# Block of recurrent, convolutional and gated branches with a routed expert layer

A Trainium2 kernel in raw Bass, and a series of changes to it. Each change is traced through the code, then its result is given.

The kernel projects 512 tokens, runs recurrent, convolution and gating branches, merges them, and then sends each token to its top 2 of 32 experts. The expert part runs in passes of 64 token slots: GpSimd gathers and scatters rows by index, the tensor engine does the expert matmuls and transposes, and ScalarE and VectorE apply the activations and the last normalisation. SyncE streams weights into four sets of six chunks. Each engine runs its own instruction list, and named semaphores order the engines, mostly with counts that grow by a fixed amount per pass. In the last normalisation, `finish(p)` leaves half-row statistics in `ln_mv`, and the tensor engine combines them into `pair` during the following pass, or after the last one.

## The inputs

The reference program's inputs, by name, type and shape:

~~~text
x: float32 [1, 512, 1024]
w_in_first: float32 [1024, 5792]
w_in_rest: float32 [0, 1024, 5824]
rwkv_mu: float32 [1, 1696]
rwkv_mu_vres: float32 [0, 32]
rwkv_w0: float32 [1, 512]
rwkv_w_up: float32 [1, 32, 512]
rwkv_a0: float32 [1, 512]
rwkv_a_up: float32 [1, 32, 512]
rwkv_g_up: float32 [1, 96, 512]
rwkv_v0: float32 [0, 512]
rwkv_v_up: float32 [0, 32, 512]
rwkv_k_k: float32 [1, 512]
rwkv_k_a: float32 [1, 512]
rwkv_r_k: float32 [1, 8, 64]
rwkv_gn_g: float32 [1, 512]
rwkv_gn_b: float32 [1, 512]
rwkv_w_o: float32 [1, 512, 1024]
sgu_ln_g: float32 [1, 256]
sgu_ln_b: float32 [1, 256]
sgu_w: float32 [1, 4, 128, 128]
sgu_b: float32 [1, 4, 128]
sgu_w_o: float32 [1, 256, 1024]
conv_dw: float32 [1, 31, 256]
conv_db: float32 [1, 256]
conv_ln_g: float32 [1, 256]
conv_ln_b: float32 [1, 256]
conv_w_o: float32 [1, 256, 1024]
w_out: float32 [1, 1024, 1024]
ln1_g: float32 [1, 1024]
ln1_b: float32 [1, 1024]
router_w: float32 [1024, 32]
router_b: float32 [32]
moe_w_gate: float32 [1, 32, 1024, 512]
moe_w_up: float32 [1, 32, 1024, 512]
moe_w_down: float32 [1, 32, 512, 1024]
ln2_g: float32 [1, 1024]
ln2_b: float32 [1, 1024]
~~~

## The kernel

This version passes the check below. Parts that the changes do not touch are left out, as marked.

~~~python
from contextlib import ExitStack
import numpy as np
import concourse.bass as bass
from concourse import mybir
F32 = mybir.dt.float32
I32 = mybir.dt.int32
U32 = mybir.dt.uint32
ALU = mybir.AluOpType
ACT = mybir.ActivationFunctionType
AX_X = mybir.AxisListType.X
ADD, SUB, MUL, MAX = ALU.add, ALU.subtract, ALU.mult, ALU.max
P = 128
T, D = 512, 1024
KT = D // P
TT = T // P
HD = 64
RW = 512
HP = RW // P
LORA_W, LORA_A, LORA_G = 32, 32, 96
SGU = 256
CONV, TAPS = 256, 31
OFF_WL = 3 * RW
OFF_GL = OFF_WL + LORA_W + LORA_A
OFF_SGU = OFF_GL + LORA_G
OFF_CONV = OFF_SGU + 2 * SGU
OFF_GATE = OFF_CONV + 2 * CONV
ALPHA = 2 ** 0.25
LN_EPS, GN_EPS = 1e-5, 64e-5
DECAY_SCALE = float(np.exp(-0.5))
N_EXP, GROUPS, TOPK, FE = 32, 4, 2, 512
PER_GROUP = N_EXP // GROUPS
SLOTS = 64
MORE = T * TOPK // SLOTS - 1
PASSES = N_EXP + MORE + 1
GU = KT * 2 * FE
WD = FE // P * D
CHUNK = 2 * 2 * FE
NCH = (GU + WD) // CHUNK
BIG = 1e30
MU, W0, A0, KK_, KA_, RK_, GNG, GNB, CDB, CLG, CLB, CDW = 0, 14, 18, 22, 26, 30, 34, 38, 42, 44, 46, 48
N_PAR = CDW + 2 * TAPS
CONSTS = {}
# ... lines 43 to 72 left out
TABLE = constant_table()
FILL = {"prep": 13, "turned": 2, "scores": 5, "solve": 1, "chain": 1, "y": 3, "var": 0}
EARLY_FILL = {"v_norm": 8, "conv_sum": 8, "conv_sq": 4, "conv_norm": 12}
CHUNKS = T // HD
GATE_TILES, EARLY = 3 * D // P, 4
PAIR_GATES = (GATE_TILES - EARLY) // HP
FILL["var"] = PAIR_GATES * KT - sum(v * {"chain": CHUNKS - 1, "solve": 5}.get(k, 1) for k, v in FILL.items())
assert FILL["var"] >= 0 and sum(EARLY_FILL.values()) == EARLY * KT and (GATE_TILES - EARLY) % HP == 0
def column_tiles():
    tiles = [(OFF_CONV + P * i, P) for i in range(4)]
    tiles += [(OFF_SGU + SGU + P * i, P) for i in range(2)]
    tiles += [(OFF_SGU + P * i, P) for i in range(2)]
    tiles += [(OFF_WL, LORA_W + LORA_A), (OFF_GL, LORA_G)]
    tiles += [(OFF_GATE + P * g, P) for g in range(EARLY)]
    g = EARLY
    for hp in range(HP):
        tiles += [(RW * n + P * hp, P) for n in range(3)]
        tiles += [(OFF_GATE + P * (g + i), P) for i in range(PAIR_GATES)]
        g += PAIR_GATES
    return tiles
TILES = column_tiles()
RING = 4
V_TILES = (4, 5)
def phase_after(tile):
    if tile < 4:
        return tile + 1
    if tile < 6:
        return 8
    return tile + 3
class Gates:
    def __init__(self):
        self.done = 0
    def step(self, n):
        first = self.done
        self.done += n
        return range(first, self.done)
def phase_of_gate(g):
    if g < EARLY:
        return 12 + g
    pair, n = divmod(g - EARLY, PAIR_GATES)
    return 12 + EARLY + (3 + PAIR_GATES) * pair + 3 + n
def program(nc, x_tok, xT, w_in, par, table, lora, rows, sgu_b, sgu_wT, w_o, w_out, router_w, zeros, w_gu, w_down, out):
    with ExitStack() as ctx:
        def sb(name, shape, dt=F32):
            return ctx.enter_context(nc.sbuf_tensor(name, shape, dt))
        def sem(name):
            return ctx.enter_context(nc.semaphore(name))
# ... lines 120 to 128 left out
        RAW = 2 * (T + 1) + 264
# ... lines 130 to 132 left out
        ARENA = 23100
# ... lines 134 to 136 left out
        proj = ctx.enter_context(nc.psum_tensor("proj", [P, 2, T], F32))
        bank = ctx.enter_context(nc.psum_tensor("bank", [P, 6, T], F32))
        def C(name):
            at, n = CONSTS[name]
            return const[:, at:at + n]
        def par_col(c):
            return par_sb[:, c:c + 1]
        CLG_S, GNG_S, EPS_CONV, EPS_GN, MU_LATE = N_PAR, N_PAR + 2, N_PAR + 6, N_PAR + 7, N_PAR + 8
        WL, HALF = (slice(0, LORA_W + LORA_A), slice(P // 2, P // 2 + LORA_W + LORA_A)), T // 2
        class Cut:
            def __init__(self, base):
                self.at = base
            def __call__(self, n, **split):
                v = arena[:, self.at:self.at + n]
                self.at += n
                assert self.at <= ARENA, self.at
                return v.rearrange(split["r"], **split["k"]) if split else v
# ... lines 154 to 156 left out
        PADDED = T + TAPS - 1
# ... lines 158 to 179 left out
        KS, VS = (slice(0, HD), slice(HD, P)), (slice(HD, P), slice(0, HD))
        def per_chunk(n):
            return cut(8 * n, r="p (h j n) -> p h j n", k=dict(h=2, j=TT))
        X0, Y0, Y1 = (per_chunk(P) for _ in range(3))
        V, AK = (per_chunk(HD) for _ in range(2))
        BR, KR = (per_chunk(P) for _ in range(2))
        L16, L16T, LX, ZT = (per_chunk(HD) for _ in range(4))
        E, ET = (arena[:, at:at + T].rearrange("p (h j n) -> p h j n", h=2, j=TT) for at in (8 * T, 10 * T))
# ... lines 188 to 201 left out
        SETS = 4
# ... lines 203 to 224 left out
        assert at == P + P // 2 and at + 2 * T <= TABLE.shape[1]
        place = {"late": 0, "raw": 0}
        def late(where, flat, n):
            at = place[where]
            place[where] += n
            return flat[:, at:at + n]
        rw_sb = late("late", late_sb, KT * N_EXP).rearrange("p (k e) -> p k e", k=KT)
        rb_sb = late("late", late_sb, N_EXP)
        scores = late("late", late_sb, TT * N_EXP).rearrange("p (c e) -> p c e", c=TT)
        sel = late("late", late_sb, TT * N_EXP).rearrange("p (c e) -> p c e", c=TT)
        top8 = late("late", late_sb, TT * GROUPS * 8).rearrange("p (n e) -> p n e", e=8)
        grp = late("late", late_sb, 3 * TT * GROUPS).rearrange("p (i n) -> p i n", i=3)
        hot = late("late", late_sb, TOPK * TT * N_EXP).rearrange("p (k c e) -> p k c e", k=TOPK, c=TT)
        slot_hot = late("late", late_sb, 8 * P).rearrange("p (n s) -> p n s", n=8)
        assert place["late"] <= 2 * RW + 2 * T
        gate_tab = late("raw", raw_flat, PASSES)
        idx_tab, up_tab, low_tab, idx_now, up_now, low_now, out_now, more_i, extra_i, first_i = (
            late("raw", raw_flat, n).bitcast(I32) for n in (PASSES, PASSES, PASSES, 1, 1, 1, 1, 1, N_EXP, N_EXP))
        warm = late("raw", raw_flat, 3)
        at = place["raw"]
        x2, x_half = raw_flat[:, at:at + T], raw_flat[:, at + T:at + 2 * T]
        assert at + 2 * T <= RAW
        chosen = late("raw", raw_flat, (TT + 1) * N_EXP).rearrange("p (c e) -> p c e", c=TT + 1)
        small = late("raw", raw_flat, 12 * TOPK * TT).rearrange("p (i n) -> p i n", i=12)
        count = late("raw", raw_flat, 6 * N_EXP).rearrange("p (i n) -> p i n", i=6)
        assert place["raw"] <= 2 * (T + 1)
        x1_dram = nc.dram_tensor("x1_rows", (T * 2, D // 2), F32).ap()
        y_dram = nc.dram_tensor("y_rows", (T * 2, D // 2), F32).ap()
        out_dram = out.rearrange("t (h d) -> (t h) d", h=2)
        s_x = [sem(f"xT_in{n}") for n in range(KT // 2)]
        s_const, s_par, s_small, s_lnrows, s_sgub = map(sem, ["const_in", "par_in", "sgu_par_in", "ln_rows_in", "sgu_bias_in"])
        s_win = [sem(f"ring_in{i}") for i in range(RING)]
        s_proj = sem("proj_done")
# ... lines 258 to 263 left out
        s_scaled = sem("gains_scaled")
        s_convacc, s_convsum, s_convsq, s_convvar, s_convn = map(sem, ["conv_acc", "conv_sum", "conv_sq", "conv_var", "conv_norm"])
        s_convout = sem("conv_out_ready")
        s_vln, s_mix, s_sguout = map(sem, ["v_normed", "mixed_in_psum", "sgu_out_ready"])
        s_early = sem("early_done")
        s_vstat, s_vroot, s_convroot = map(sem, ["v_variance", "v_deviation", "conv_deviation"])
        s_norm, s_yroot, s_lnvar, s_lnroot = map(sem, ["kk_norm", "y_deviation", "ln_variance", "ln_deviation"])
        s_lora_in = sem("lora_in")
        s_lora, s_th = sem("lora_shifted"), sem("lora_activated")
        s_z, s_iclr, s_decay = map(sem, ["z_in_psum", "iclr_ready", "decay_ready"])
        s_sq, s_ss, s_pr, s_bs, s_ch = map(sem, ["kk_squared", "kk_norm_psum", "rk_product", "bonus_psum", "channels_ready"])
        s_v = sem("v_ready")
        s_tr, s_tma, s_tmd = map(sem, ["turned", "turned_out_act", "turned_out_dve"])
        s_sc, s_scev = sem("scores_psum"), sem("scores_out")
        s_dm, s_da, s_dd = sem("solve_psum"), sem("solve_out_act"), sem("solve_out_dve")
        s_init, s_diag, s_out2 = sem("state_init"), sem("chunk_products_ready"), sem("output_maps_ready")
        s_zero, s_cumlog, s_cum = sem("zeros_set"), sem("decay_logs_summed"), sem("decay_products_ready")
        s_cm, s_ce = sem("chain_psum"), sem("chain_out")
        s_ymm, s_yc, s_var, s_out = map(sem, ["y_psum", "y_squared", "y_var", "pair_done"])
        s_wo = [sem(f"w_o_in{n}") for n in range(2)]
        s_wout, s_xtok = map(sem, ["w_out_in", "x_tok_in"])
        s_mm3, s_mread, s_m3, s_merged = map(sem, ["branches_psum", "branches_read", "products_ready", "merged_ready"])
        s_mx, s_pre = sem("mixed_psum"), sem("residual_added")
        s_x1, s_ost = sem("x1_ready"), sem("out_rows_stored")
        s_begun, s_more = map(sem, ["gathers_begun", "further_passes_ready"])
        s_first, s_lnback, s_base = map(sem, ["first_passes_ready", "ln2_rows_in", "half_rows_ready"])
        s_x1st, s_rw = sem("x1_stored"), sem("router_par_in")
        s_x1Tp, s_x1T, s_scp, s_score = map(sem, ["x1T_psum", "x1T_out", "scores_in_psum", "scores_ready"])
        s_chosen, s_rank, s_hot, s_tabp, s_tab, s_idxf = map(sem, ["chosen_ready", "rank_psum", "one_hots_ready", "table_psum", "tables_ready", "indices_float"])
        s_w = [[sem(f"w_in{b}_{c}") for c in range(NCH)] for b in range(SETS)]
        s_used = sem("w_used")
        s_idx, s_xe, s_xe0 = sem("index_ready"), sem("tokens_in"), sem("tokens_zeroed")
        s_low, s_up, s_outidx = sem("lower_index_ready"), sem("upper_index_ready"), sem("out_index_ready")
        s_xeTp, s_xeT, s_hp, s_silu, s_h, s_hTp, s_hT, s_yp, s_ye, s_yst, s_ylow = map(
            sem, ["xeT_psum", "xeT_out", "h_psum", "silu_ready", "h_ready", "hT_psum", "hT_out", "ye_psum", "ye_ready",
                  "lower_rows_stored", "lower_rows_in"])
        s_stat, s_pair, s_dev, s_root, s_x2 = map(sem, ["half_stats", "pair_stats_psum", "deviation_in", "deviation", "x2_ready"])
        s_norm2, s_y0 = sem("last_norm_steps"), sem("lower_rows_zeroed")
        block = ctx.enter_context(nc.Block())
        @block.sync
        def _(sp):
            wv = w_in.rearrange("(k p) c -> p k c", p=P)
            for k in range(0, KT, 2):
                sp.dma_start(xT_sb[:, k:k + 2, :], xT[:, k:k + 2, :]).then_inc(s_x[k // 2], 16)
                for n in range(2):
                    sp.dma_start(ring[:, n, k:k + 2, :], wv[:, k:k + 2, TILES[n][0]:TILES[n][0] + P]).then_inc(s_x[k // 2], 16)
            for n, (c0, w) in enumerate(TILES):
# ... lines 311 to 330 left out
            def chunk_src(e, c):
                n = c * CHUNK
                return w_gu[e, :, n:n + CHUNK] if n < GU else w_down[e, :, n - GU:n - GU + CHUNK]
            def load(b, c, e):
                sp.dma_start(w_chunk[b][c], chunk_src(e, c)).then_inc(s_w[b][c], 16)
# ... lines 336 to 360 left out
            for i, dst in ((0, y_e), (1, x2)):
                for h in range(2):
                    at = 2 * SGU + 2 * D + D * i + T * h
                    sp.dma_start(dst[SLOTS * h:SLOTS * h + SLOTS, :],
                                 rows[:, at:at + T].partition_broadcast(SLOTS).rearrange("p a d -> p (a d)")).then_inc(s_lnback, 16)
            def reload(e, b, used):
                for c in range(NCH):
                    sp.wait_ge(s_used, used + c + 2)
                    n = c * CHUNK
                    src = w_gu[bass.ds(e, 1), :, n:n + CHUNK] if n < GU else w_down[bass.ds(e, 1), :, n - GU:n - GU + CHUNK]
                    sp.dma_start(w_chunk[b][c], src.rearrange("a p n -> (a p) n")).then_inc(s_w[b][c], 16)
            with sp.Fori(1, N_EXP // SETS) as i:
                for b in range(SETS):
                    reload(sp.snap(i * SETS + b, min_val=0, max_val=N_EXP - 1), b, i * (SETS * NCH) + (b - SETS) * NCH)
        @block.gpsimd
        def _(pool):
# ... lines 377 to 382 left out
            pool.memset(conv_in[:, :, 0:TAPS - 1], 0.0).then_inc(s_pads, 1)
            pool.memset(raw[:, :, 0:1], 0.0).then_inc(s_pads, 1)
            pool.wait_ge(s_small, 32)
            pool.affine_select(out=sgu_w, in_=sgu_w, compare_op=ALU.is_ge, fill=0.0, base=0,
# ... lines 387 to 422 left out
            def gather(p):
                pool.tensor_copy(idx_now[:, 0:1], idx_tab[:, bass.ds(p, 1)]).then_inc(s_idx, 1)
                pool.wait_ge(s_idx, p + 1)
                pool.sem_inc(s_begun, 1)
                pool.indirect_dma_start(xe, None, x1_dram, bass.IndirectOffsetOnAxis(ap=idx_now[:, 0:1], axis=0),
                                        bounds_check=last_half_row, oob_is_err=False).then_inc(s_xe, 16)
            def next_tokens(p):
                pool.wait_ge(s_xe, p * 16 + 16)
                pool.wait_ge(s_xeTp, p + 1)
                pool.wait_ge(s_base, p + 1)
                gather(p + 1)
            def lower_rows(p, first=False):
                pool.tensor_copy(up_now[:, 0:1], up_tab[:, bass.ds(p, 1)]).then_inc(s_up, 1)
                pool.wait_ge(s_up, p + 1)
                if not first:
                    pool.wait_ge(s_yst, p * 16)
                pool.sem_inc(s_begun, 1)
                pool.indirect_dma_start(y_low, None, y_dram, bass.IndirectOffsetOnAxis(ap=up_now[:, 0:1], axis=0),
                                        bounds_check=last_half_row, oob_is_err=False).then_inc(s_ylow, 16)
            def scatter_lower(p):
                pool.tensor_copy(low_now[:, 0:1], low_tab[:, bass.ds(p, 1)]).then_inc(s_low, 1)
                pool.wait_ge(s_low, p + 1)
                pool.wait_ge(s_ye, p + 2)
                pool.sem_inc(s_begun, 1)
                pool.indirect_dma_start(y_dram, bass.IndirectOffsetOnAxis(ap=low_now[:, 0:1], axis=0), y_e, None,
                                        bounds_check=last_half_row, oob_is_err=False).then_inc(s_yst, 16)
            def scatter_out(p, first=False):
                if not first:
                    pool.wait_ge(s_ost, p * 16)
                pool.tensor_copy(out_now[:, 0:1], up_tab[:, bass.ds(p, 1)]).then_inc(s_outidx, 1)
                pool.wait_ge(s_outidx, p + 1)
                pool.wait_ge(s_x2, p + 1)
                pool.sem_inc(s_begun, 1)
                pool.indirect_dma_start(out_dram, bass.IndirectOffsetOnAxis(ap=out_now[:, 0:1], axis=0), x2, None,
                                        bounds_check=last_half_row, oob_is_err=False).then_inc(s_ost, 16)
            def one_pass(p, first=False):
                scatter_lower(p)
                next_tokens(p + 1)
                scatter_out(p, first)
                pool.wait_ge(s_ylow, p * 16 + 16)
                lower_rows(p + 1)
            gather(0)
            pool.wait_ge(s_more, 1)
            pool.memset(y_low, 0.0).then_inc(s_xe0, 1)
            next_tokens(0)
            pool.wait_ge(s_xe0, 2)
            pool.wait_ge(s_y0, 16 * (T // SLOTS))
            lower_rows(0, first=True)
            one_pass(0, first=True)
            with pool.Fori(1, N_EXP - 1) as i:
                one_pass(i)
            more = pool.value_load(more_i[0:1, 0:1], min_val=0, max_val=MORE)
            with pool.If(more > 0):
                with pool.Fori(0, more) as i:
                    one_pass(i + (N_EXP - 1))
            scatter_out(more + (N_EXP - 1))
            pool.wait_ge(s_ost, more * 16 + 16 * N_EXP)
            pool.wait_ge(s_yst, more * 16 + 16 * (N_EXP - 1))
            pool.wait_ge(s_ylow, more * 16 + 16 * N_EXP)
            pool.wait_ge(s_xe, more * 16 + 16 * (N_EXP + 1))
        @block.scalar
        def _(act):
            act.dma_start(par_sb[:, 0:N_PAR], par).then_inc(s_par, 16)
            act.dma_start(par_sb[WL[1], MU_LATE:MU_LATE + 2], par[WL[0], MU + 12:MU + 14]).then_inc(s_par, 16)
            state_ = {"phase": 0, "raw": 0, "seq": 0}
            def take(out, func, rows_=P, **kw):
                ph = state_["phase"]
                act.wait_ge(s_proj, ph + 1)
                n = SGU if 4 <= ph < 8 else T
                act.activation(out, proj[0:rows_, ph % 2, 0:n], func, **kw).then_inc(s_projfree, 1)
                state_["phase"] += 1
            def take_raw(rows_=P):
                n = state_["raw"]
                if n == 0:
                    act.wait_ge(s_pads, 2)
                if n >= 2:
                    act.wait_ge(s_rawfree, n - 1)
                ph = state_["phase"]
                act.wait_ge(s_proj, ph + 1)
                act.activation(raw[0:rows_, n % 2, 1:T + 1], proj[0:rows_, ph % 2, :], ACT.Copy).then_inc(s_projfree, 1)
                state_["phase"] += 1
                state_["raw"] += 1
            for i in range(2):
                take(conv_val[:, i, :], ACT.Copy)
# ... lines 507 to 514 left out
            act.wait_ge(s_proj, ph + 1)
            act.activation(raw[WL[0], 0, 1:HALF + 1], proj[WL[0], ph % 2, 0:HALF], ACT.Copy)
            act.activation(raw[WL[1], 0, 1:HALF + 2], proj[WL[1], ph % 2, 0:HALF + 1], ACT.Copy).then_inc(s_projfree, 1)
            state_["phase"] += 1
            state_["raw"] += 1
            take_raw(LORA_G)
            gate = Gates()
            def evac_gates(n):
                for mm in gate.step(n):
                    if mm % KT == KT - 1:
                        g = mm // KT
                        assert state_["phase"] == phase_of_gate(g)
                        take(gates[:, g, :], ACT.Sigmoid)
            act.wait_ge(s_vstat, 1)
            act.activation(sgu_rs, sgu_rs, ACT.Sqrt).then_inc(s_vroot, 1)
            evac_gates(EARLY_FILL["v_norm"])
            act.wait_ge(s_lora, 2)
# ... lines 532 to 539 left out
            act.wait_ge(s_convvar, 1)
            act.activation(conv_rs, bank[:, 1, :], ACT.Sqrt, bias=par_col(EPS_CONV)).then_inc(s_convroot, 1)
            for i in range(2):
                act.wait_ge(s_convn, i + 1)
# ... lines 544 to 548 left out
            for hp in range(HP):
# ... lines 550 to 558 left out
                act.wait_ge(s_ss, hp + 1)
                act.activation(norm, bank[:, 2, :], ACT.Sqrt).then_inc(s_norm, 1)
                evac_gates(FILL["prep"])
                act.wait_ge(s_tr, 4 * hp + 1)
# ... lines 563 to 570 left out
                def out(stage, *copies):
                    for g in range(2):
                        act.wait_ge(s_dm, 22 * hp + 2 * (stage - 1) + g + 1)
                        for dst, b in copies:
                            d = dst(g)
                            n = d.shape[-1]
                            ins = act.activation(d, bank[:, 3 * g + b, 0:TT * n].rearrange("p (j n) -> p j n", j=TT), ACT.Copy)
                        ins.then_inc(s_da, 1)
# ... lines 579 to 595 left out
                act.wait_ge(s_var, hp + 1)
                act.activation(yrs, bank[:, 1, :], ACT.Sqrt, bias=par_col(EPS_GN)).then_inc(s_yroot, 1)
                evac_gates(FILL["var"])
            for c in range(TT + 1):
                if c < TT:
                    act.wait_ge(s_lnvar, c + 1)
                    act.activation(ln_rs[:, c:c + 1], ln_rs[:, c:c + 1], ACT.Sqrt).then_inc(s_lnroot, 1)
                if c:
                    act.wait_ge(s_x1Tp, c)
# ... lines 605 to 608 left out
            act.activation(scores[:, :, :], bank[:, 4, 0:TT * N_EXP].rearrange("p (c e) -> p c e", c=TT), ACT.Sigmoid).then_inc(s_score, 1)
            def half_rows(p):
                act.wait_ge(s_xe, p * 16 + 16)
                act.wait_ge(s_ye, p + 1)
                act.activation(x_half, xe, ACT.Copy, scale=ALPHA / 2).then_inc(s_base, 1)
            def one_pass(p):
                act.activation(warm[:, 1:2], warm[:, 0:1], ACT.Silu)
                act.wait_ge(s_hp, p + 1)
                act.activation(h_e, bank[:, 0, 0:FE // 2], ACT.Silu).then_inc(s_silu, 1)
                half_rows(p + 1)
                act.activation(warm[:, 2:3], warm[:, 0:1], ACT.Sqrt)
                act.wait_ge(s_dev, p + 1)
                act.activation(half_rs[:, 2:3], pair[:, 1:2], ACT.Sqrt, bias=half_rs[:, 1:2], scale=0.5).then_inc(s_root, 1)
            half_rows(0)
            with act.Fori(0, N_EXP) as i:
                one_pass(i)
            act.wait_ge(s_more, 1)
            more = act.value_load(more_i[0:1, 0:1], min_val=0, max_val=MORE)
            with act.If(more > 0):
                with act.Fori(0, more) as i:
                    one_pass(i + N_EXP)
        @block.vector
        def _(dve):
            seq = {"n": 0, "raw": 0}
            def then(ins):
                seq["n"] += 1
                ins.then_inc(s_dve, 1)
                dve.wait_ge(s_dve, seq["n"])
# ... lines 637 to 657 left out
            def shift(dst, mu, rows_=P, done=None):
                n = seq["raw"]
                seq["raw"] += 1
                ph = 10 + n if n < 2 else 12 + EARLY + (3 + PAIR_GATES) * ((n - 2) // 3) + (n - 2) % 3
                dve.wait_ge(s_projfree, ph + 1)
                now, before = raw[0:rows_, n % 2, 1:T + 1], raw[0:rows_, n % 2, 0:T]
                then(dve.tensor_tensor(dst, before, now, SUB))
                dve.scalar_tensor_tensor(dst, dst, par_sb[0:rows_, MU + mu:MU + mu + 1], now, MUL, ADD).then_inc(s_rawfree, 1)
# ... lines 666 to 685 left out
            for i in range(2):
                dve.tensor_tensor(conv_sq[:, i, :], conv_acc[:, i, :], conv_acc[:, i, :], MUL).then_inc(s_convsq, 1)
            seq["raw"] += 1
            dve.wait_ge(s_projfree, 11)
            for at, half in enumerate(WL):
                ins = dve.tensor_tensor(wl_al[half, 0:HALF], raw[half, 0, at:at + HALF], raw[half, 0, at + 1:at + 1 + HALF], SUB)
            then(ins)
            for at, (half, mu) in enumerate(zip(WL, (MU + 12, MU_LATE))):
                ins = dve.scalar_tensor_tensor(wl_al[half, 0:HALF], wl_al[half, 0:HALF], par_sb[half, mu:mu + 1],
                                               raw[half, 0, at + 1:at + 1 + HALF], MUL, ADD)
            ins.then_inc(s_rawfree, 1)
            shift(gl[0:LORA_G, :], 13, LORA_G)
            dve.wait_ge(s_rawfree, 2)
            dve.sem_inc(s_lora, 2)
            dve.wait_ge(s_convroot, 1)
            then(dve.reciprocal(conv_rs, conv_rs))
# ... lines 702 to 754 left out
                def mask(name, n=P):
                    at = CONSTS[name][0]
                    return const[:, at:at + n].unsqueeze(1).broadcast_to([P, 2 * TT, n])
                def both(t):
                    return t.rearrange("p h j n -> p (h j) n")
# ... lines 760 to 772 left out
                def stage(n, f):
                    for g in range(2):
                        dve.wait_ge(s_dm, 22 * hp + 2 * (n - 1) + g + 1)
                        f(g, lambda b, n=P: bank[:, 3 * g + b, 0:TT * n].rearrange("p (j n) -> p j n", j=TT)).then_inc(s_dd, 1)
                def grow(g, b):
                    return dve.tensor_tensor(ZT[:, g], ZT[:, g], b(2, HD), ADD)
# ... lines 779 to 784 left out
                def once(g, b):
                    dve.tensor_copy(ET[:, g], b(2, HD))
                    return dve.tensor_tensor(L16[:, g], b(2, HD), mask("ident_twice", HD)[:, 0:TT, :], ADD)
# ... lines 788 to 791 left out
                def maps(n, g, dst, own):
                    src = bank[:, 3 * g + 1:3 * g + 3, :].rearrange("p c (j w n) -> p w j c n", j=TT, w=2)[:, n]
                    return dve.tensor_tensor(dst[:, g].rearrange("p j (c n) -> p j c n", c=2), src, own.rearrange("p (j c n) -> p j c n", j=TT, c=2), ADD)
# ... lines 795 to 839 left out
            def bc(name, shape, n=None):
                v = C(name) if n is None else C(name)[:, 0:n]
                return v.unsqueeze(1).broadcast_to([P, shape, n or CONSTS[name][1]])
            NG = TT * GROUPS
# ... lines 844 to 862 left out
            GATE_, RANK, QUOT, BASE, PASS_, LEFT, TMP, ROW = range(2, 10)
# ... lines 864 to 874 left out
            KC = TOPK * TT
# ... lines 876 to 882 left out
            def picked(dst, row):
                then(dve.tensor_tensor(work, hot_f, row, MUL))
                then(dve.tensor_reduce(small[:, dst, :], work, AX_X, ADD))
# ... lines 886 to 901 left out
            EXTRA, INCL, FIRST, ZERO = range(4)
            NM = T // SLOTS - 1
# ... lines 904 to 916 left out
            dve.tensor_copy(extra_i[:, :], count[:, EXTRA, :])
            dve.tensor_copy(first_i[:, :], count[:, FIRST, :]).then_inc(s_first, 1)
            def over_passes(v):
                return v.unsqueeze(2).broadcast_to([P, KC, PASSES])
# ... lines 921 to 929 left out
            dve.tensor_copy(gate_tab[:, :], tab[:, 2, :])
            dve.tensor_scalar(half_rs[:, 0:1], C("half"), 4.0 * T, None, ADD)
            dve.tensor_scalar(idx_tab[:, :], tab[:, 0, :], C("half"), 4.0 * T, ADD, ADD).then_inc(s_tab, 1)
            dve.tensor_scalar(up_tab[:, :], tab[:, 1, :], C("half"), 4.0 * T, ADD, ADD)
            lower = chosen[:, :, :].rearrange("p c e -> p (c e)")[:, 0:PASSES]
            then(dve.tensor_copy(lower, tab[:, 1, :]))
            then(dve.tensor_tensor(lower, tab[:, 0, :], lower, SUB))
            then(dve.tensor_scalar(low_tab[:, :], lower, half_rs[:, 0:1], None, ADD))
            dve.tensor_copy(more_i[:, :], count[:, INCL, N_EXP - 1:N_EXP]).then_inc(s_more, 1)
            dve.wait_ge(s_more, 1)
            def products(p):
                dve.wait_ge(s_hp, p + 1)
                dve.wait_ge(s_silu, p + 1)
                dve.tensor_tensor(h_e, h_e, bank[:, 0, FE // 2:FE], MUL).then_inc(s_h, 1)
                turned(p + 1)
                dve.wait_ge(s_hTp, p + 1)
                dve.tensor_copy(hT, bank[:, 3, 0:FE // 2].rearrange("p (c s) -> p c s", c=2)).then_inc(s_hT, 1)
            half_mv = ln_mv[:, 0, :]
            mean, dev_in, root = half_rs[:, 0:1], half_rs[:, 1:2], half_rs[:, 2:3]
            def finish(p, first=False):
                dve.wait_ge(s_yp, p + 2)
                dve.wait_ge(s_base, p + 1)
                if not first:
                    dve.wait_ge(s_yst, p * 16)
                dve.scalar_tensor_tensor(y_e, bank[:, 1, :], gate_tab[:, bass.ds(p, 1)], x_half, MUL, ADD).then_inc(s_ye, 1)
                dve.wait_ge(s_ye, p + 2)
                dve.wait_ge(s_ylow, p * 16 + 16)
                if not first:
                    dve.wait_ge(s_ost, p * 16)
                dve.tensor_tensor(x2, y_e, y_low, ADD).then_inc(s_norm2, 1)
                dve.wait_ge(s_norm2, p * 5 + 1)
                dve.bn_stats(ln_stat[:, 0, 0:6], x2).then_inc(s_norm2, 1)
                dve.wait_ge(s_norm2, p * 5 + 2)
                dve.memset(half_rs[:, 3:4], 0.0)
                dve.bn_aggr(half_mv, ln_stat[:, 0, 0:6]).then_inc(s_stat, 1)
                dve.wait_ge(s_pair, p + 2)
                dve.tensor_scalar(mean, pair[:, 0:1], 0.5, None, MUL)
                dve.scalar_tensor_tensor(dev_in, pair[:, 0:1], -0.5, half_mv[:, 0:1], MUL, ADD).then_inc(s_norm2, 1)
                dve.wait_ge(s_norm2, p * 5 + 3)
                dve.tensor_scalar(dev_in, dev_in, dev_in, LN_EPS, MUL, ADD).then_inc(s_dev, 1)
                dve.scalar_tensor_tensor(x2, x2, mean, ln2_g, SUB, MUL).then_inc(s_norm2, 1)
                dve.wait_ge(s_root, p + 1)
                dve.reciprocal(root, root).then_inc(s_norm2, 1)
                dve.wait_ge(s_norm2, p * 5 + 5)
                dve.scalar_tensor_tensor(x2, x2, root, ln2_b, MUL, ADD).then_inc(s_x2, 1)
            def turned(p):
                dve.wait_ge(s_xeTp, p + 1)
                dve.tensor_copy(xeT, bank[:, 2, :].rearrange("p (c s) -> p c s", c=4)).then_inc(s_xeT, 1)
            turned(0)
            dve.sem_inc(s_ye, 1)
            dve.sem_inc(s_stat, 1)
            products(0)
            dve.wait_ge(s_lnback, 64)
            dve.tensor_copy(ln2_g, y_e)
            then(dve.tensor_copy(ln2_b, x2))
            finish(0, first=True)
            with dve.Fori(1, N_EXP) as i:
                products(i)
                finish(i)
            more = dve.value_load(more_i[0:1, 0:1], min_val=0, max_val=MORE)
            with dve.If(more > 0):
                with dve.Fori(0, more) as i:
                    products(i + N_EXP)
                    finish(i + N_EXP)
        @block.tensor
        def _(pe):
            st = {"phase": 0, "tile": 0}
            def open_phase():
                ph = st["phase"]
                st["phase"] += 1
                if ph >= 2:
                    pe.wait_ge(s_projfree, ph - 1)
                return ph % 2
            def tile_in():
                n = st["tile"]
                st["tile"] += 1
                pe.wait_ge(s_win[n % RING], 16 * (n // RING + (n % RING >= 2)))
                return n % RING
            def channels(w=P):
                slot, b = tile_in(), open_phase()
                for k in range(KT):
                    ins = pe.matmul(proj[0:w, b, :], ring[:, slot, k, 0:w], xT_sb[:, k, :], start=(k == 0), stop=(k == KT - 1))
                ins.then_inc(s_proj, 1)
# ... lines 1013 to 1041 left out
            def fill(n):
                for mm in gate.step(n):
                    k = mm % KT
                    if k == 0:
                        gate_at["slot"], gate_at["bank"] = tile_in(), open_phase()
                    ins = pe.matmul(proj[:, gate_at["bank"], :], ring[:, gate_at["slot"], k, :], xT_sb[:, k, :],
                                    start=(k == 0), stop=(k == KT - 1))
                    if k == KT - 1:
                        ins.then_inc(s_proj, 1)
# ... lines 1051 to 1059 left out
            for i in range(2):
                for c in range(TT):
                    for at in range(2):
                        g = 2 * i + at
                        ins = pe.matmul(bank[HD * at:HD * at + HD, 2 + i, c * P:(c + 1) * P], sgu_v[:, c, g * HD:(g + 1) * HD],
                                        sgu_w[:, g, :], start=True, stop=True)
            ins.then_inc(s_mix, 1)
            fill(EARLY_FILL["conv_sq"])
# ... lines 1068 to 1072 left out
            for hp in range(HP):
# ... lines 1074 to 1083 left out
                for at, half in enumerate(WL):
                    for b, up in enumerate((slice(half.start, half.start + LORA_W), slice(half.start + LORA_W, half.stop))):
                        ins = pe.matmul(bank[:, 4 * b + at, 0:HALF], lora_sb[up, 0, ch], wl_al[up, 0:HALF], start=True, stop=True)
                ins.then_inc(s_z, 1)
                channels()
                pe.wait_ge(s_sq, hp + 1)
                pe.matmul(bank[:, 2, :], C("head_ones"), sq, start=True, stop=True).then_inc(s_ss, 1)
                pe.wait_ge(s_pr, hp + 1)
                pe.matmul(bank[:, 3, :], C("head_ones"), kkn, start=True, stop=True).then_inc(s_bs, 1)
                fill(FILL["prep"])
                pe.wait_ge(s_ch, hp + 1)
# ... lines 1095 to 1116 left out
                fill(FILL["scores"])
                def stage(acts, dves, products, more=0):
                    for g in range(2):
                        if acts:
# ... lines 1121 to 1154 left out
                for g in range(2):
                    pe.wait_ge(s_da, 16 * hp + 14 + g + 1)
                    for j in range(TT):
# ... lines 1158 to 1161 left out
                        for c in range(2):
                            ins = pe.matmul(bank[VS[g], 3 * g + 1 + c, at], V[t[c], g, j, :], KR[t[c], g, j, :], start=False, stop=True)
                    ins.then_inc(s_dm, 1)
                pe.wait_ge(s_init, 4 * hp + 4)
                for c in range(CHUNKS - 1):
                    for h in range(2):
# ... lines 1168 to 1171 left out
                        pe.matmul(bank[KS[h], 0, HD * (c % 2):HD * (c % 2) + HD], gh[:, h, c // 2, HD * (c % 2):HD * (c % 2) + HD],
                                  state[:, c, h, :], start=True, stop=True).then_inc(s_cm, 1)
                    fill(FILL["chain"])
                pe.wait_ge(s_ce, 2 * (CHUNKS - 1) * (hp + 1))
                pe.wait_ge(s_out2, 2 * hp + 2)
                for c in range(CHUNKS):
                    for h in range(2):
                        ins = pe.matmul(bank[HD * h:HD * h + HD, 3, HD * c:HD * c + HD], state[:, c, h, :],
                                        out2[:, h, c // 2, HD * (c % 2):HD * (c % 2) + HD], start=True, stop=True)
                ins.then_inc(s_ymm, 1)
                pe.matmul(bank[:, 5, :], lora_sb[0:LORA_G, 1, ch], gl[0:LORA_G, :], start=True, stop=True)
                fill(FILL["y"])
                pe.wait_ge(s_yc, hp + 1)
                pe.matmul(bank[:, 1, :], C("head_ones"), ysq, start=True, stop=True).then_inc(s_var, 1)
                fill(FILL["var"])
            for m in range(KT):
# ... lines 1188 to 1199 left out
            def mix(c):
                for i in range(2):
                    n = 2 * c + i
                    if n >= 2:
                        pe.wait_ge(s_pre, n - 1)
                    for k in range(KT):
                        if n == 0:
                            pe.wait_ge(s_merged, k + 1)
                        ins = pe.matmul(proj[:, n % 2, :], merged[:, k, c * P:(c + 1) * P], wout_sb[:, k, T * i:T * i + T],
                                        start=(k == 0), stop=(k == KT - 1))
                    ins.then_inc(s_mx, 1)
            def turn_x1(c):
                pe.wait_ge(s_x1, c + 1)
                if c >= 2:
                    pe.wait_ge(s_x1T, c - 1)
                for k in range(KT):
                    ins = pe.transpose(bank[:, 2 * (c % 2) + k // 4, P * (k % 4):P * (k % 4) + P], x1[:, c, k * P:(k + 1) * P], C("ident"))
                ins.then_inc(s_x1Tp, 1)
            def router(c):
                pe.wait_ge(s_x1T, c + 1)
                for k in range(KT):
                    ins = pe.matmul(bank[:, 4, c * N_EXP:(c + 1) * N_EXP], x1T[:, c % 2, k, :], rw_sb[:, k, :],
                                    start=(k == 0), stop=(k == KT - 1))
                if c == TT - 1:
                    ins.then_inc(s_scp, 1)
# ... lines 1225 to 1237 left out
            for n in range(TT + 1, 1, -1):
                pe.matmul(bank[:, 5, (TT + 1 - n) * N_EXP:(TT + 1) * N_EXP], C("ones"), chosen[:, 0:n, :], start=(n == TT + 1), stop=False)
            pe.matmul(bank[:, 5, 0:TT * N_EXP], C("earlier"), chosen[:, 1:, :], start=False, stop=True).then_inc(s_rank, 1)
            for n in range(TOPK * TT):
                if n % 2 == 0:
# ... lines 1243 to 1248 left out
            def turn(p):
                pe.wait_ge(s_xe, p * 16 + 16)
                pe.wait_ge(s_xeT, p)
                for c in range(4):
                    ins = pe.transpose(bank[:, 2, c * P:(c + 1) * P], xe[:, c * P:(c + 1) * P], C("ident"))
                ins.then_inc(s_xeTp, 1)
            def pair_stats(p):
                pe.wait_ge(s_stat, p + 1)
                for h in range(2):
                    ins = pe.matmul(pair[SLOTS * h:SLOTS * h + SLOTS, :], C("ident_twice"), ln_mv[:, 0, :], start=True, stop=True)
                ins.then_inc(s_pair, 1)
            def one_pass(p, b, loads, last):
                pe.wait_ge(s_xeT, p + 1)
                gu = [v.rearrange("p (k h n) -> p k h n", k=2, h=2) for v in w_chunk[b][0:4]]
                for k in range(KT):
                    if k == 4:
                        pair_stats(p)
                    if k % 2 == 0:
                        pe.wait_ge(s_w[b][k // 2], loads)
                    for h in range(2):
                        ins = pe.matmul(bank[SLOTS * h:SLOTS * h + SLOTS, 0, :], xeT[:, k % 4, SLOTS * (k // 4):SLOTS * (k // 4) + SLOTS],
                                        gu[k // 2][:, k % 2, h, :], start=(k == 0), stop=(k == KT - 1))
                    if k == KT - 1:
                        ins.then_inc(s_hp, 1)
                    elif k % 2 == 1 and last:
                        ins.then_inc(s_used, 1)
                turn(p + 1)
                pe.wait_ge(s_h, p + 1)
                for c in range(2):
                    ins = pe.transpose(bank[:, 3, c * P:(c + 1) * P], h_e[:, c * P:(c + 1) * P], C("ident"))
                ins.then_inc(s_hTp, 1)
                if last:
                    pe.sem_inc(s_used, 1)
                pe.wait_ge(s_hT, p + 1)
                pe.wait_ge(s_ye, p + 1)
                wd = [v.rearrange("p (f h n) -> p f h n", f=2, h=2) for v in w_chunk[b][4:6]]
                for f in range(4):
                    if f % 2 == 0:
                        pe.wait_ge(s_w[b][4 + f // 2], loads)
                    for h in range(2):
                        ins = pe.matmul(bank[SLOTS * h:SLOTS * h + SLOTS, 1, :], hT[:, f % 2, SLOTS * (f // 2):SLOTS * (f // 2) + SLOTS],
                                        wd[f // 2][:, f % 2, h, :], start=(f == 0), stop=(f == 3))
                    if f == 1 and last:
                        ins.then_inc(s_used, 1)
                ins.then_inc(s_yp, 1)
            turn(0)
            pe.wait_ge(s_first, 1)
            pe.sem_inc(s_yp, 1)
            def expert(e, b, loads):
                extra = pe.value_load(extra_i[0:1, bass.ds(e, 1)], min_val=0, max_val=MORE)
                first = pe.value_load(first_i[0:1, bass.ds(e, 1)], min_val=0, max_val=PASSES - 2)
                pe.wait_ge(s_yp, first + 1)
                pe.sem_inc(s_used, 1)
                with pe.If(extra > 0):
                    with pe.Fori(0, extra) as n:
                        one_pass(first + n, b, loads, False)
                one_pass(first + extra, b, loads, True)
            with pe.Fori(0, N_EXP // SETS) as i:
                for b in range(SETS):
                    expert(pe.snap(i * SETS + b, min_val=0, max_val=N_EXP - 1), b, i * 16 + 16)
            pe.wait_ge(s_more, 1)
            more = pe.value_load(more_i[0:1, 0:1], min_val=0, max_val=MORE)
            pair_stats(more + N_EXP)
def tiles_of(v):
    return v.reshape(-1, P).T
def kernel(**inputs):
    import concourse.bacc as bacc
    from concourse.bass_utils import run_bass_kernel_spmd
    a = {k: np.asarray(v) for k, v in inputs.items()}
# ... lines 1318 to 1348 left out
    }
    nc = bacc.Bacc("TRN2", target_bir_lowering=False, num_devices=1)
    aps = []
    for name, v in arrays.items():
        arrays[name] = v = np.ascontiguousarray(v)
        aps.append(nc.dram_tensor(name, v.shape, mybir.dt.from_np(v.dtype), kind="ExternalInput").ap())
    out = nc.dram_tensor("out", (T, D), F32, kind="ExternalOutput").ap()
# ... lines 1356 to 1359 left out
~~~

## The check

Each version is built for the chip and then run in the instruction-level simulator with its race detector on. The run must end, and the outputs must be finite and agree with the reference within bounds. A version can fail by a data race (a PSUM bank conflict among them), a semaphore race, a deadlock, NaN or inf, wrong values, a read of memory that it has not written, or a refusal by the build. The simulator fills memory that was never written with NaN and refuses most reads of bytes that still belong to an earlier tile.

## Change 1, to the kernel above

~~~diff
--- before.py
+++ after.py
@@ -1261,7 +1261,7 @@
                 pe.wait_ge(s_xeT, p + 1)
                 gu = [v.rearrange("p (k h n) -> p k h n", k=2, h=2) for v in w_chunk[b][0:4]]
                 for k in range(KT):
-                    if k == 4:
+                    if k == 2:
                         pair_stats(p)
                     if k % 2 == 0:
                         pe.wait_ge(s_w[b][k // 2], loads)
~~~

The change moves the call of `pair_stats(p)` in the tensor engine's `one_pass` from before the `k == 4` matmuls to before the `k == 2` matmuls. Two things are to be checked: whether `s_stat` can reach `p + 1` with only the first two `k` steps of pass `p` issued, and whether every read of `pair` for the previous pass is finished before `pair_stats` overwrites it.

`pair_stats(p)` waits for `s_stat` at p + 1. `dve.sem_inc(s_stat, 1)` gives the first count and the `bn_aggr` of `finish(q)` raises it to q + 2, so pass p needs `finish(p - 1)`. Before its `bn_aggr`, that call waits for `s_yp` at p + 1, from tensor pass p - 1, and `s_base` at p, raised before ACT pass p - 1. Its `s_yst` count comes from a scatter behind `s_ye` at p, from `finish(p - 2)`, and its `s_ylow` and `s_ost` counts come from DMAs issued after `s_x2` reaches p - 1, which needs `s_pair` at p, from `pair_stats(p - 1)`. All of these precede pass p on the tensor queue, so two issued `k` steps are enough.

The new matmuls overwrite what pass p - 2 read from `pair`. DVE reads it for `mean` and then `dev_in`, and waits for the `s_norm2` increment of `dev_in`. ACT reads it in the `Sqrt` that raises `s_root`, and `finish(p - 2)` waits for that count at p - 1. Only then does `finish(p - 1)` run and release `s_stat`. The wait is inside `pair_stats`, so it moves with the call.

Verdict: it passes the check.

Result: the version passed the check.

## Change 2, on top of change 1

~~~diff
--- before.py
+++ after.py
@@ -240,7 +240,7 @@
         gate_tab = late("raw", raw_flat, PASSES)
         idx_tab, up_tab, low_tab, idx_now, up_now, low_now, out_now, more_i, extra_i, first_i = (
             late("raw", raw_flat, n).bitcast(I32) for n in (PASSES, PASSES, PASSES, 1, 1, 1, 1, 1, N_EXP, N_EXP))
-        warm = late("raw", raw_flat, 3)
+        warm = late("raw", raw_flat, 2)
         at = place["raw"]
         x2, x_half = raw_flat[:, at:at + T], raw_flat[:, at + T:at + 2 * T]
         assert at + 2 * T <= RAW
@@ -431,11 +431,10 @@
                 pool.wait_ge(s_xeTp, p + 1)
                 pool.wait_ge(s_base, p + 1)
                 gather(p + 1)
-            def lower_rows(p, first=False):
+            def lower_rows(p):
                 pool.tensor_copy(up_now[:, 0:1], up_tab[:, bass.ds(p, 1)]).then_inc(s_up, 1)
                 pool.wait_ge(s_up, p + 1)
-                if not first:
-                    pool.wait_ge(s_yst, p * 16)
+                pool.wait_ge(s_yst, p * 16 + 1)
                 pool.sem_inc(s_begun, 1)
                 pool.indirect_dma_start(y_low, None, y_dram, bass.IndirectOffsetOnAxis(ap=up_now[:, 0:1], axis=0),
                                         bounds_check=last_half_row, oob_is_err=False).then_inc(s_ylow, 16)
@@ -446,19 +445,18 @@
                 pool.sem_inc(s_begun, 1)
                 pool.indirect_dma_start(y_dram, bass.IndirectOffsetOnAxis(ap=low_now[:, 0:1], axis=0), y_e, None,
                                         bounds_check=last_half_row, oob_is_err=False).then_inc(s_yst, 16)
-            def scatter_out(p, first=False):
-                if not first:
-                    pool.wait_ge(s_ost, p * 16)
+            def scatter_out(p):
+                pool.wait_ge(s_ost, p * 16 + 1)
                 pool.tensor_copy(out_now[:, 0:1], up_tab[:, bass.ds(p, 1)]).then_inc(s_outidx, 1)
                 pool.wait_ge(s_outidx, p + 1)
                 pool.wait_ge(s_x2, p + 1)
                 pool.sem_inc(s_begun, 1)
                 pool.indirect_dma_start(out_dram, bass.IndirectOffsetOnAxis(ap=out_now[:, 0:1], axis=0), x2, None,
                                         bounds_check=last_half_row, oob_is_err=False).then_inc(s_ost, 16)
-            def one_pass(p, first=False):
+            def one_pass(p):
                 scatter_lower(p)
                 next_tokens(p + 1)
-                scatter_out(p, first)
+                scatter_out(p)
                 pool.wait_ge(s_ylow, p * 16 + 16)
                 lower_rows(p + 1)
             gather(0)
@@ -467,17 +465,18 @@
             next_tokens(0)
             pool.wait_ge(s_xe0, 2)
             pool.wait_ge(s_y0, 16 * (T // SLOTS))
-            lower_rows(0, first=True)
-            one_pass(0, first=True)
-            with pool.Fori(1, N_EXP - 1) as i:
+            pool.sem_inc(s_yst, 1)
+            pool.sem_inc(s_ost, 1)
+            lower_rows(0)
+            with pool.Fori(0, N_EXP - 1) as i:
                 one_pass(i)
             more = pool.value_load(more_i[0:1, 0:1], min_val=0, max_val=MORE)
             with pool.If(more > 0):
                 with pool.Fori(0, more) as i:
                     one_pass(i + (N_EXP - 1))
             scatter_out(more + (N_EXP - 1))
-            pool.wait_ge(s_ost, more * 16 + 16 * N_EXP)
-            pool.wait_ge(s_yst, more * 16 + 16 * (N_EXP - 1))
+            pool.wait_ge(s_ost, more * 16 + 16 * N_EXP + 1)
+            pool.wait_ge(s_yst, more * 16 + 16 * (N_EXP - 1) + 1)
             pool.wait_ge(s_ylow, more * 16 + 16 * N_EXP)
             pool.wait_ge(s_xe, more * 16 + 16 * (N_EXP + 1))
         @block.scalar
@@ -615,8 +614,8 @@
                 act.activation(warm[:, 1:2], warm[:, 0:1], ACT.Silu)
                 act.wait_ge(s_hp, p + 1)
                 act.activation(h_e, bank[:, 0, 0:FE // 2], ACT.Silu).then_inc(s_silu, 1)
+                act.activation(warm[:, 1:2], warm[:, 0:1], ACT.Sqrt)
                 half_rows(p + 1)
-                act.activation(warm[:, 2:3], warm[:, 0:1], ACT.Sqrt)
                 act.wait_ge(s_dev, p + 1)
                 act.activation(half_rs[:, 2:3], pair[:, 1:2], ACT.Sqrt, bias=half_rs[:, 1:2], scale=0.5).then_inc(s_root, 1)
             half_rows(0)
@@ -946,21 +945,18 @@
                 dve.tensor_copy(hT, bank[:, 3, 0:FE // 2].rearrange("p (c s) -> p c s", c=2)).then_inc(s_hT, 1)
             half_mv = ln_mv[:, 0, :]
             mean, dev_in, root = half_rs[:, 0:1], half_rs[:, 1:2], half_rs[:, 2:3]
-            def finish(p, first=False):
+            def finish(p):
                 dve.wait_ge(s_yp, p + 2)
                 dve.wait_ge(s_base, p + 1)
-                if not first:
-                    dve.wait_ge(s_yst, p * 16)
+                dve.wait_ge(s_yst, p * 16 + 1)
                 dve.scalar_tensor_tensor(y_e, bank[:, 1, :], gate_tab[:, bass.ds(p, 1)], x_half, MUL, ADD).then_inc(s_ye, 1)
                 dve.wait_ge(s_ye, p + 2)
                 dve.wait_ge(s_ylow, p * 16 + 16)
-                if not first:
-                    dve.wait_ge(s_ost, p * 16)
+                dve.wait_ge(s_ost, p * 16 + 1)
                 dve.tensor_tensor(x2, y_e, y_low, ADD).then_inc(s_norm2, 1)
                 dve.wait_ge(s_norm2, p * 5 + 1)
                 dve.bn_stats(ln_stat[:, 0, 0:6], x2).then_inc(s_norm2, 1)
                 dve.wait_ge(s_norm2, p * 5 + 2)
-                dve.memset(half_rs[:, 3:4], 0.0)
                 dve.bn_aggr(half_mv, ln_stat[:, 0, 0:6]).then_inc(s_stat, 1)
                 dve.wait_ge(s_pair, p + 2)
                 dve.tensor_scalar(mean, pair[:, 0:1], 0.5, None, MUL)
@@ -982,7 +978,7 @@
             dve.wait_ge(s_lnback, 64)
             dve.tensor_copy(ln2_g, y_e)
             then(dve.tensor_copy(ln2_b, x2))
-            finish(0, first=True)
+            finish(0)
             with dve.Fori(1, N_EXP) as i:
                 products(i)
                 finish(i)
~~~

The change starts `s_yst` and `s_ost` at 1 to drop the first-pass cases, narrows `warm`, moves the `Sqrt` warm-up before `half_rows`, and drops a memset. Two things are to be checked: whether `s_yst` and `s_ost` may take `pool.sem_inc` beside DMA increments with every wait still meaning landed rows, and whether nothing needs `half_rs[:, 3:4]` or `warm[:, 2:3]`.

Both `pool.sem_inc` lines precede the first scatter on their semaphores, and each scatter adds 16, so p landed scatters give p * 16 + 1. `scatter_lower(p)` follows `s_ye` at p + 2, raised after `finish(p)` waited for that `s_yst` count; `scatter_out(p)` waits for its own. One scatter per semaphore is in flight, so a partial count never passes. The Trainium skill's "DMA: Bandwidth & Descriptors" asks for a zero count at first use; this departs from it.

`finish` works on columns 0 to 2 of `half_rs`, and the memset carried no increment. The narrower `warm`, however, puts the `Sqrt` into `warm[:, 1:2]`, which the `Silu` at the head of the same pass writes.

Between those writes ACT waits only for `s_hp`. The head `Silu` has no `then_inc`, and ACT's next increment, `s_silu`, stands behind that wait, so `s_hp` cannot prove the `Silu` complete. Pass 0 already has two unordered writes; pass 1's `Silu` against this `Sqrt` comes later. The column is warm-up scratch, so a chip's outputs would be unharmed.

Verdict: it fails with a data race.

Result: the version failed with a data race.

~~~text
RaceCondition: Single-core race (core 0)
WRITE(raw) without proper synchronization with prior op WRITE(raw) which is Activation instruction #177, but this WRITE is only synchronized with Activation instructions through #175.
Prior Instruction I-1107 : ACT Activation out=[dt.float32@raw_set+262:[[1290, 128], [1, 1]]] in=[dt.float32@raw_set+261:[[1290, 128], [1, 1]], 0, 1, 0] func=ActivationFunctionType.Silu 
Current Instruction I-1112 : ACT Activation out=[dt.float32@raw_set+262:[[1290, 128], [1, 1]]] in=[dt.float32@raw_set+261:[[1290, 128], [1, 1]], 0, 1, 0] func=ActivationFunctionType.Sqrt 
~~~

## Change 3, to the kernel above

This one passes the check and is taken as given; later changes start from it.

~~~diff
--- before.py
+++ after.py
@@ -286,7 +286,7 @@
         s_mx, s_pre = sem("mixed_psum"), sem("residual_added")
         s_x1, s_ost = sem("x1_ready"), sem("out_rows_stored")
         s_begun, s_more = map(sem, ["gathers_begun", "further_passes_ready"])
-        s_first, s_lnback, s_base = map(sem, ["first_passes_ready", "ln2_rows_in", "half_rows_ready"])
+        s_first, s_lnback, s_xnow = map(sem, ["first_passes_ready", "ln2_rows_in", "x_rows_in_psum"])
         s_x1st, s_rw = sem("x1_stored"), sem("router_par_in")
         s_x1Tp, s_x1T, s_scp, s_score = map(sem, ["x1T_psum", "x1T_out", "scores_in_psum", "scores_ready"])
         s_chosen, s_rank, s_hot, s_tabp, s_tab, s_idxf = map(sem, ["chosen_ready", "rank_psum", "one_hots_ready", "table_psum", "tables_ready", "indices_float"])
@@ -298,6 +298,7 @@
             sem, ["xeT_psum", "xeT_out", "h_psum", "silu_ready", "h_ready", "hT_psum", "hT_out", "ye_psum", "ye_ready",
                   "lower_rows_stored", "lower_rows_in"])
         s_stat, s_pair, s_dev, s_root, s_x2 = map(sem, ["half_stats", "pair_stats_psum", "deviation_in", "deviation", "x2_ready"])
+        s_base, s_sum, s_gains = sem("lower_rows_summed"), sem("rows_summed"), sem("gains_in_psum")
         s_norm2, s_y0 = sem("last_norm_steps"), sem("lower_rows_zeroed")
         block = ctx.enter_context(nc.Block())
         @block.sync
~~~

## Change 4, on top of change 3

~~~diff
--- before.py
+++ after.py
@@ -1262,7 +1262,7 @@
                 pe.wait_ge(s_xeT, p + 1)
                 gu = [v.rearrange("p (k h n) -> p k h n", k=2, h=2) for v in w_chunk[b][0:4]]
                 for k in range(KT):
-                    if k == 4:
+                    if k == 2:
                         pair_stats(p)
                     if k % 2 == 0:
                         pe.wait_ge(s_w[b][k // 2], loads)
~~~

The change calls `pair_stats(p)` two `k` steps earlier in the tensor engine's `one_pass`, before the `k == 2` matmuls rather than the `k == 4` ones. Two things are to be checked: whether `finish(p - 1)` can reach its `s_stat` increment without any later matmul of pass `p`, and whether the `start=True` matmuls into `pair` leave the open accumulation in `bank[:, 0, :]` intact.

Tensor pass q raises `s_hp` to q + 1, `s_xeTp` to q + 2, `s_hTp` to q + 1 and `s_yp` to q + 2. `products(p - 1)` waits for p, p + 1 and p on the first three, and `finish(p - 1)` for `s_yp` at p + 1, so pass p - 1 supplies all four. The row DMAs it waits for belong to GpSimd pass p - 2 or earlier; their `s_x2` count, p - 1, needs `s_pair` at p, which `pair_stats(p - 1)` gives. ACT raises `s_base` to p and then `s_silu` to p, the latter behind `s_hp` at p, which pass p - 1 gives. No later matmul of pass p is required.

The group in `bank[:, 0, :]` opens at `k == 0` and closes at `k == 7`. By the Trainium skill's "PSUM — Partial Sum Buffer", a starting matmul clears written bits over its own 2 KiB bank in the partition quadrants it writes, and 512 fp32 fill exactly one. In the version it starts from, the call already stands inside the open group, after four `k` steps. Were `pair` in that bank, that version would not have its correct outputs: on a chip they would lose those four products. `pair` therefore lies in another bank, its place is unchanged, and the sums of `k` 0 and 1 keep their bits.

Verdict: it passes the check.

Result: the version passed the check.
